# A change to a kernel

A Trainium2 kernel in raw Bass. Each change is traced through the code before it is run; then its result is given, and at the end why.

## The inputs

From the reference program:

~~~python
D_MODEL = 1024
BATCH = 1
SEQ = 512
DEPTH = 2
DEC_BATCH = 8
DEC_SEQ = 16
PAST_LEN = 256
CHUNK = 64
N_HEADS = 8
HEAD_DIM = 64
ATT_W = N_HEADS * HEAD_DIM
IDX_HEADS = 4
IDX_DIM = 64
TOPK_MAX = 256
CONV_W = 512
CONV_K = 3
D_FF = 2816
Q_BLOCK = 64
ROPE_THETA = 10000.0
EPS = 1e-6
NEG = -1e30
IDX_SCALE = (IDX_DIM ** -0.5) * (IDX_HEADS ** -0.5)
IN_SIZES = (ATT_W, ATT_W, ATT_W, IDX_HEADS * IDX_DIM, IDX_DIM, IDX_HEADS, CONV_W, CONV_W, CONV_W, 2 * D_MODEL)
W_IN_COLS = sum(IN_SIZES)
kernel_name = 'dsa_shortconv_macaron_stream_step'
_drawn_inputs = setup_inputs
def setup_inputs(seed: int = 0) -> dict:
    key = jax.random.key(seed)
    ks = jax.random.split(key, 20)
    f = jnp.float32
    def w(k, shape, fan_in):
        return jax.random.normal(k, shape, f) * (fan_in ** -0.5)
    def gain(k, shape):
        return 1.0 + 0.01 * jax.random.normal(k, shape, f)
    return {
        'x_prompt': jax.random.normal(ks[0], (BATCH, SEQ, D_MODEL), f),
        'x_sample': jax.random.normal(ks[1], (DEC_BATCH, DEC_SEQ, D_MODEL), f),
        'cache_k': jax.random.normal(ks[2], (DEPTH, DEC_BATCH, PAST_LEN, N_HEADS, HEAD_DIM), f),
        'cache_v': jax.random.normal(ks[3], (DEPTH, DEC_BATCH, PAST_LEN, N_HEADS, HEAD_DIM), f),
        'cache_kidx': jax.random.normal(ks[4], (DEPTH, DEC_BATCH, PAST_LEN, IDX_DIM), f),
        'state_conv': jax.random.normal(ks[5], (DEPTH, DEC_BATCH, CONV_K - 1, CONV_W), f),
        'ffn1_norm': gain(ks[6], (DEPTH, D_MODEL)),
        'ffn1_up': w(ks[7], (DEPTH, D_MODEL, 2 * D_FF), D_MODEL),
        'ffn1_down': w(ks[8], (DEPTH, D_FF, D_MODEL), D_FF),
        'mix_norm': gain(ks[9], (DEPTH, D_MODEL)),
        'w_in': w(ks[10], (DEPTH, D_MODEL, W_IN_COLS), D_MODEL),
        'conv_w': w(ks[11], (DEPTH, CONV_K, CONV_W), CONV_K),
        'w_branch': w(ks[12], (DEPTH, ATT_W + CONV_W, D_MODEL), ATT_W),
        'w_out': w(ks[13], (DEPTH, D_MODEL, D_MODEL), D_MODEL),
        'ffn2_norm': gain(ks[14], (DEPTH, D_MODEL)),
        'ffn2_up': w(ks[15], (DEPTH, D_MODEL, 2 * D_FF), D_MODEL),
        'ffn2_down': w(ks[16], (DEPTH, D_FF, D_MODEL), D_FF),
        'final_norm': gain(ks[17], (D_MODEL,)),
    }
def setup_inputs(seed=0):
    import zlib
    import numpy as np
    out = dict(_drawn_inputs(seed))
    spreads = {}
    factors = {'ffn1_norm': 4.025,
     'ffn2_norm': 51.784,
     'final_norm': 188.797,
     'mix_norm': 3.648,
     'cache_k': 3.185,
     'cache_v': 4.357}
    for name, (base, spread) in spreads.items():
        noise = np.random.default_rng([zlib.crc32(name.encode()), seed]).standard_normal(out[name].shape)
        drawn = base * np.exp(spread * noise) if base else spread * noise
        out[name] = __import__('jax').numpy.asarray(drawn.astype(out[name].dtype))
    for name, factor in factors.items():
        out[name] = (out[name] * factor).astype(out[name].dtype)
    return out
~~~

## The kernel

This version passes the check below. Parts that the changes do not touch are left out, as marked.

~~~python
from contextlib import ExitStack
import numpy as np
import concourse.bass as bass
from concourse import mybir
D_MODEL, SEQ, DEPTH, STREAMS, NEW, PAST = 1024, 512, 2, 8, 16, 256
HEADS, HD, ATT_W = 8, 64, 512
IDX_HEADS, CONV_W, D_FF = 4, 512, 2816
EPS = 1e-6
TOP_PROMPT = min(256, SEQ // 4)
TOP_STREAM = min(256, (PAST + NEW) // 4)
P = 128
T = SEQ + STREAMS * NEW
# ... lines 13 to 18 left out
AB = ATT_W // P
CB = CONV_W // P
FFN_TILES = 2 * FB + KB * len(GROUPS)
Q_AT, V_AT = 3, 3 + 2 * AB + 1
PROJ = V_AT + KB // 2 + 3 * CB
PROJ_RES = 3 + 2 * AB + 1 + 3 * CB
MIX_TILES = PROJ + 3 * KB + KB
FFN1_AT, MIX_AT, FFN2_AT = 0, FFN_TILES, FFN_TILES + MIX_TILES
GATE_AT = MIX_AT + PROJ
OUT_AT = GATE_AT + 3 * KB
TILES = 2 * FFN_TILES + MIX_TILES
MIX_RES, GATE_RES = FFN_TILES, FFN_TILES + PROJ_RES
OUT_RES, FFN2_RES = GATE_RES + 2 * KB, GATE_RES + 3 * KB
RESULTS = FFN2_RES + FFN_TILES
ALL_TILES = DEPTH * TILES
# ... lines 34 to 36 left out
IDX_UNITS = [(t, h) for t in (3, 2, 1) for h in range(IDX_HEADS)] + [(4, h) for h in range(IDX_HEADS)]
# ... lines 38 to 42 left out
for _b in range(STREAMS):
# ... lines 44 to 46 left out
GROUP_OF, _g = [], -1
for _kind, _a, _ in ATT_UNITS:
    _g += 1 if _kind == "stream" or _a % 2 == 0 else 0
    GROUP_OF.append(_g)
PROMPT_BEFORE = [sum(k == "prompt" for k, _, _ in ATT_UNITS[:u]) for u in range(NU)]
# ... lines 52 to 58 stand in the diff
LATE_CONV = 3 * CB - EARLY_CONV
PIECES = [[] for _ in range(NU + 3)]
for _i in range(LATE_CONV * KB):
    PIECES[_i * (NU + 1) // (LATE_CONV * KB)].append(divmod(_i, KB))
F = mybir.dt.float32
R = mybir.dt.float32r
# ... lines 65 to 68 left out
def build(nc, wts, x_in, gains_in, cos_in, sin_in, ident_in, bmask_in, convw_in, state_in,
          kcache_in, vcache_in, kidx_in, y_out, k_out, v_out, ki_out, conv_out):
    ctx = ExitStack()
    with ctx:
        spot = [(nc.sbuf_base + 31) // 32 * 32]
        def at(name, shape, dt, offset):
            return nc.alloc_sbuf_tensor_at(name, shape, dt, offset=offset)
# ... lines 76 to 83 left out
        g_hi, g_hi_at = new("g_hi", [P, KB, T], R)
        g_lo, g_lo_at = new("g_lo", [P, KB, T], R)
        w_raw, _ = new("w_raw", [P, 2, KB * P])
        w_hi, _ = new("w_hi", [P, 2, KB * P], R)
        w_lo, _ = new("w_lo", [P, 2, KB * P], R)
# ... lines 89 to 96 left out
        m_hi, mix_at = new("m_hi", [P, KB, T], R)
        m_lo, _ = new("m_lo", [P, KB, T], R)
        part = 4 * T
# ... lines 100 to 112 left out
        q_diag = at("q_diag", [P, 2, AB, P], F, sq_at)
        v_lo_part = at("v_lo_part", [P, 2, P], F, sq_at + 4 * 2 * AB * P)
        cache_words = AB * KEYS + 2 * ATT_W
        caches, cache_at = new("caches", [P, 2, cache_words])
        k_cache = [caches[:, i, 0:AB * KEYS].rearrange("p (c n) -> p c n", c=AB) for i in range(2)]
        v_cache = [caches[:, i, AB * KEYS:] for i in range(2)]
        wiT = at("wiT", [P, T], F, cache_at)
        scores = at("scores", [P, 9 * P], F, cache_at)
        s_scores = at("s_scores", [P, SLOTS], F, cache_at + 4 * 9 * P)
        ki_cache = at("ki_cache", [P, 4, PAST], F, cache_at + 4 * cache_words)
        qi_diag = at("qi_diag", [P, 2, 4, P], F, cache_at + 4 * cache_words + 16 * PAST)
        assert 9 * P + SLOTS <= cache_words and 4 * PAST + 8 * P <= cache_words
        tmp, _ = new("tmp", [P, 3, T])
        prob, prob_at = new("prob", [P, 2, 4 * P])
        bmask_f = at("bmask_f", [P, P], F, prob_at)
        prob3 = at("prob3", [P, 4 * P], F, mix_at + 10 * part)
        pT = [at("pT0", [P, 4, 2, P], R, g_lo_at + 4096), at("pT1", [P, 4, 2, P], R, mix_at + 8 * part)]
        probs = [prob[:, 0, :], prob[:, 1, :], prob3[:, :]]
        s_mask, _ = new("s_mask", [P, KEYS], B16)
        bmask, _ = new("bmask", [P, P], B16)
        ident, _ = new("ident", [P, P])
        ident_b, _ = new("ident_b", [P, P], B16)
        spread, _ = new("spread", [P, 2, HEADS, NEW], B16)
        ones, _ = new("ones", [P, 1])
        gains, _ = new("gains", [P, (3 * DEPTH + 1) * KB])
        gain, _ = new("gain", [P, KB])
        convw, _ = new("convw", [P, CB, 3])
        state, _ = new("state", [P, CB, STREAMS, 2])
        tails, _ = new("tails", [P, CB, 2 + 2 * STREAMS])
# ... lines 142 to 159 left out
        class Signal:
            def __init__(self, name, per_layer, ahead=0):
                self.sem = ctx.enter_context(nc.semaphore(name))
                self.per_layer, self.ahead = per_layer, ahead
            def count(self, L, k):
                return L * self.per_layer + (k + self.ahead)
# ... lines 166 to 169 left out
        hi_ready = Signal("hi_ready", TILES)
        lo_ready = Signal("lo_ready", TILES)
        tile_done = Signal("tile_done", TILES)
        evacuated = Signal("evacuated", RESULTS, 2)
# ... lines 174 to 197 left out
        layer_in = Signal("layer_in", 48)
# ... lines 199 to 202 left out
        idx_products = Signal("idx_products", 16)
        relu_done = Signal("relu_done", 16)
        idx_added = Signal("idx_added", 16)
        scores_ready = Signal("scores_ready", 1)
        top_found = Signal("top_found", NROUNDS)
# ... lines 208 to 214 stand in the diff
        q_diag_cleared = Signal("q_diag_cleared", 1)
        q_placed = Signal("q_placed", STREAMS)
        cache_in = [Signal(f"cache_in{i}", 16 * STREAMS) for i in range(2)]
        logits_done = Signal("logits_done", NU)
# ... lines 219 to 232 left out
        o_kept = Signal("o_kept", NG)
# ... lines 234 to 249 left out
        def _(sp):
            for j in range(KB):
                if j in (0, 3):
                    s = j // 3
                    sp.dma_start(w_raw[:, s, :], wts[s]).then_inc(raw_in[s], 16)
                sp.dma_start(x[:, j, :], x_in[:, j, :]).then_inc(x_landed[j], 16)
            for dst, src in ((ident[:, :], ident_in), (bmask_f[:, :], bmask_in)):
                sp.dma_start(dst, src).then_inc(consts_in, 16)
            for dst, src in ((cos_t[:, :], cos_in), (sin_t[:, :], sin_in)):
                sp.dma_start(dst, src).then_inc(tables_in.sem, 16)
            with sp.Fori(0, ALL_TILES // 2) as i:
                for s in range(2):
                    sp.wait_ge(lo_ready.sem, 2 * i + (s + 1))
# ... lines 263 to 273 stand in the diff
                whi, wlo = w_hi[:, s, c * P:(c + 1) * P], w_lo[:, s, c * P:(c + 1) * P]
                for n, (w, a) in enumerate(((whi, rhs_hi), (whi, rhs_lo), (wlo, rhs_hi))):
                    for half in range(2):
                        ins = nc.tensor.matmul(out[:, half, :], w, a[:, half * HALF:(half + 1) * HALF],
                                               start=first and n == 0, stop=last and n == 2)
                return ins
            def linear(L, n, m, s, hi, lo, blocks=KB, before_last=None, out=None, after_block=None):
                out = res(s) if out is None else out
                pe.wait_ge(evacuated.sem, evacuated.count(L, m - 1))
                pe.wait_ge(lo_ready.sem, lo_ready.count(L, n + 1))
# ... lines 284 to 290 left out
            def first_linear(L, n, m, p):
                s = n % 2
                pe.wait_ge(evacuated.sem, evacuated.count(L, m - 1))
                pe.wait_ge(lo_ready.sem, lo_ready.count(L, n + 1))
# ... lines 295 to 300 left out
            def value_tile(L, j):
                n = MIX_AT + V_AT + j
                pe.wait_ge(lo_ready.sem, lo_ready.count(L, n + 1))
# ... lines 304 to 391 left out
            def turn(L, u):
# ... lines 393 to 398 left out
                for c in range(blocks_of(u)):
                    src = strips[:, b % 2, :] if kind == "stream" and c == 2 else probs[u % 3][:, c * P:(c + 1) * P]
# ... lines 401 to 429 left out
            with pe.Fori(0, DEPTH) as L:
# ... lines 431 to 447 left out
                pe.wait_ge(evacuated.sem, evacuated.count(L, m - 1))
                for part_ in range(2):
                    pe.wait_ge(lo_ready.sem, lo_ready.count(L, n + 1))
# ... lines 451 to 464 left out
                pe.wait_ge(layer_in.sem, layer_in.count(L, 48))
# ... lines 466 to 468 left out
                pe.wait_ge(relu_done.sem, relu_done.count(L, len(IDX_UNITS)))
                pe.wait_ge(evacuated.sem, evacuated.count(L, m - 1))
# ... lines 471 to 477 left out
                pe.wait_ge(evacuated.sem, evacuated.count(L, m))
                for step in range(NU + 3):
                    if step < NU:
                        logits(L, step)
                    for tile, c in PIECES[step]:
                        n, m = CONV_AT + EARLY_CONV + tile, CONV_RES + EARLY_CONV + tile
                        if c == 0:
                            pe.wait_ge(evacuated.sem, evacuated.count(L, m))
                            pe.wait_ge(lo_ready.sem, lo_ready.count(L, n + 1))
                        ins = passes(res(0), n % 2, c, h_hi[:, c, :], h_lo[:, c, :], c == 0, c == KB - 1)
                        if c == KB - 1:
                            ins.then_inc(tile_done.sem, 1)
                    if 0 <= step - 2 < NU:
                        turn(L, step - 2)
# ... lines 492 to 501 stand in the diff
                            for c in range(KB):
                                ins = passes(res(s), ring, c, h_hi[:, c, :], h_lo[:, c, :], c == 0, c == KB - 1)
                            ins.then_inc(tile_done.sem, 1)
                        ring = (3 * j2 + 2) % 2
                        pe.wait_ge(o_att_lo.sem, o_att_lo.count(L, AB))
                        pe.wait_ge(lo_ready.sem, lo_ready.count(L, GATE_AT + 3 + 3 * j2 + 6 * jj))
                        pe.wait_ge(mixed.sem, mixed.count(L, 3 * j2 + 6 * jj))
                        for part_ in range(2):
                            for c in range(AB):
                                b = part_ * AB + c
                                ins = passes(bank[:, 2 * part_:2 * part_ + 2, 0:HALF], ring, b,
                                             g_hi[:, b, :], g_lo[:, b, :], c == 0, c == AB - 1)
                        ins.then_inc(tile_done.sem, 1)
                with pe.Fori(0, KB // 2) as i:
# ... lines 516 to 525 left out
        def _(act):
            def split(L, k, i=0, step=2):
                s = k % 2
                act.wait_ge(tile_done.sem, L * TILES + (k - 1) + (step * i))
                act.wait_ge(raw_in[s], L * (8 * TILES) + 16 * (k // 2 + 1) + (8 * step) * i)
                nc.scalar.activation(w_hi[:, s, :], w_raw[:, s, :], ACT.Copy).then_inc(hi_ready.sem, 1)
            def norm_block(L, p, j):
                nc.scalar.activation(h_hi[:, j, :], x[:, j, :], ACT.Copy,
                                     scale=gain[:, j:j + 1]).then_inc(h_hi_done.sem, 1)
# ... lines 535 to 540 left out
            def closing(L, n0, m0, p):
                for j in range(KB):
                    split(L, n0 + j + 2)
                    act.wait_ge(evacuated.sem, evacuated.count(L, m0 + j + 1))
                    norm_block(L, p, j)
                root(L, p)
            def ffn(L, f, n0, m0):
                done = 0
                for g, nb in enumerate(GROUPS):
                    with act.Fori(0, nb) as i:
                        split(L, n0 + 2, i)
                        act.wait_ge(evacuated.sem, evacuated.count(L, m0 + 1 + 2 * i))
                        nc.scalar.activation(tmp[:, 1, :], tmp[:, 0, :], ACT.Silu).then_inc(silu_done.sem, 1)
                        split(L, n0 + 3, i)
                        act.wait_ge(evacuated.sem, evacuated.count(L, m0 + 2 + 2 * i))
                        nc.scalar.activation(g_hi[:, i, :], tmp[:, 2, :], ACT.Copy).then_inc(g_hi_done.sem, 1)
# ... lines 557 to 564 left out
            def relu(L, u):
                n = IDX_COLS[IDX_UNITS[u][0]]
                act.wait_ge(idx_products.sem, idx_products.count(L, u + 1))
# ... lines 568 to 576 left out
            def place_qi(L, h):
                if h >= 2:
                    act.wait_ge(idx_products.sem, idx_products.count(L, 12 + h - 1))
                src = qiT[64 * (h % 2):64 * (h % 2) + 64, h // 2, SEQ:T].rearrange(
# ... lines 581 to 590 left out
            def place_q(L, b):
                if b >= 2:
                    act.wait_ge(logits_done.sem, logits_done.count(L, 5 * (b - 2) + 1))
                for par in range(2):
                    dst = q_diag[64 * par:64 * par + 64, b % 2, :, :].rearrange("p c n -> p (c n)")
                    dst = diagonal(dst, 16 * par, P + 2 * NEW, AB)
                    src = qT[64 * par:64 * par + 64, :, SEQ + NEW * b:SEQ + NEW * (b + 1)]
# ... lines 598 to 611 left out
            def take_turned(L, u):
                kind, b, _ = ATT_UNITS[u]
                nb, k = blocks_of(u), PROMPT_BEFORE[u]
                if kind == "stream":
                    if b:
                        act.wait_ge(pv_done.sem, pv_done.count(L, u - 4))
                    to = pT_s[:, 0:nb * P]
                else:
                    if k >= 2:
                        act.wait_ge(pv_done.sem, pv_done.count(L, unit_of_prompt(k - 2) + 1))
                    to = pT[k % 2][:, 0:nb, 0, :]
                act.wait_ge(turned.sem, turned.count(L, u + 1))
                src = turn_bank[:, 0:nb * P]
                if kind == "prompt":
                    src = src.rearrange("p (c q) -> p c q", q=P)
                nc.scalar.activation(to, src, ACT.Copy).then_inc(pT_hi.sem, 1)
            def split_kq(L, h):
# ... lines 629 to 633 left out
                nc.scalar.activation(q_both[lane, h % 2, :], qT[lane, h // 2, 0:SEQ], ACT.Copy).then_inc(kq_hi.sem, 1)
            def split_v(L, h):
# ... lines 636 to 638 left out
                nc.scalar.activation(v_both[h % 2][:, :, at_:at_ + 64], v_sb[:, 0:4, h * HD:(h + 1) * HD],
                                     ACT.Copy).then_inc(v_hi.sem, 1)
            def take_v_lo(L, u):
# ... lines 642 to 647 left out
                src = out_banks[GROUP_OF[u] % 2].rearrange("p (a two q) -> p a two q", a=2, two=2)
                nc.scalar.activation(v_lo_part[mine:mine + 64, :, :], src[other:other + 64, :, 0, :],
                                     ACT.Copy).then_inc(v_lo_out.sem, 1)
            act.dma_start(gains[:, :], gains_in).then_inc(gains_landed, 16)
            def first_split(s):
                act.wait_ge(raw_in[s], 16)
                nc.scalar.activation(w_hi[:, s, :], w_raw[:, s, :], ACT.Copy).then_inc(hi_ready.sem, 1)
# ... lines 655 to 662 left out
            with act.Fori(0, DEPTH) as L:
                ffn(L, 0, FFN1_AT, 0)
                act.dma_start(convw[:, :, :], convw_in[L]).then_inc(layer_in.sem, 16)
                act.dma_start(state[:, :, :, :], state_in[L]).then_inc(layer_in.sem, 16)
                act.dma_start(ki_cache[:, :, :], kidx_in[L]).then_inc(layer_in.sem, 16)
# ... lines 668 to 670 left out
                def swap_halves():
# ... lines 672 to 676 left out
                    src = res(m % 2)
                    scale = HD ** -0.5 if 3 <= turns < 3 + AB else 1.0
                    for quarter in range(4):
                        to, from_ = 32 * (quarter ^ 1), 32 * (quarter % 2 if ki else quarter)
                        ins = nc.scalar.activation(halves(tmp[to:to + 32, turns % 2, :]), src[from_:from_ + 32],
                                                   ACT.Copy, scale=scale)
                    if ki:
                        nc.scalar.activation(halves(wiT[64:64 + IDX_HEADS, :]), src[64:64 + IDX_HEADS],
                                             ACT.Copy).then_inc(swapped.sem, 1)
# ... lines 686 to 691 stand in the diff
                        act.wait_ge(evacuated.sem, evacuated.count(L, m + 1))
                        nc.scalar.activation(tails[:, ct, 0:2], tmp[:, 1, SEQ - 2:SEQ], ACT.Copy)
                        nc.scalar.activation(
# ... lines 695 to 703 stand in the diff
                        qi_hi(L, 1)
                    if n == MIX_AT + 4:
                        act.wait_ge(roped.sem, roped.count(L, 3))
                        nc.scalar.activation(ki_hi[:, :], kiT[:, :], ACT.Copy).then_inc(idx_hi.sem, 1)
                    if n == MIX_AT + Q_AT + 2:
                        for u in range(8):
                            relu(L, u)
                    if n == MIX_AT + Q_AT + 3:
# ... lines 712 to 721 left out
                for what in (["rope"] * 3 + ["half", "rope"] + ["rope"] * (2 * AB - 1) + ["v"] * (KB // 2)
                             + ["conv"] * EARLY_CONV):
                    turn_of(n)
                    if n == MIX_AT + V_AT:
                        act.wait_ge(idx_products.sem, idx_products.count(L, len(IDX_UNITS)))
# ... lines 727 to 748 left out
                for step in range(NU + 4):
# ... lines 750 to 753 left out
                    if step < NU:
                        kind, b, _ = ATT_UNITS[step]
                        exps(L, step)
                        if kind == "stream" and b + 1 < STREAMS:
# ... lines 758 to 762 left out
                    if step % 5 == 4 and step // 5 + 2 < STREAMS:
                        act.wait_ge(pv_done.sem, pv_done.count(L, 5 * (step // 5) + 1))
                        load_cache(L, step // 5 + 2)
                    for tile, c in PIECES[step] if step < NU + 3 else []:
# ... lines 767 to 772 stand in the diff
                act.dma_start(cos_t[:, :], cos_in).then_inc(tables_in.sem, 16)
                act.wait_ge(o_kept.sem, o_kept.count(L, NG))
                act.dma_start(sin_t[:, :], sin_in).then_inc(tables_in.sem, 16)
                for c in range(AB):
                    nc.scalar.activation(g_hi[:, c, :], qT[:, c, :], ACT.Copy).then_inc(o_att_hi.sem, 1)
                act.wait_ge(stored.sem, stored.count(L, 48))
                with act.Fori(0, KB // 2) as jj:
                    for j2 in range(2):
                        for s in range(2):
                            split(L, GATE_AT + 3 * j2 + s + 2, jj, 6)
                            act.wait_ge(evacuated.sem, evacuated.count(L, GATE_RES + 1 + 2 * j2 + s + 4 * jj))
                            nc.scalar.activation(tmp[:, s, :], tmp[:, s, :], ACT.Sigmoid).then_inc(gate_done.sem, 1)
                        split(L, GATE_AT + 3 * j2 + 4, jj, 6)
                        act.wait_ge(mixed.sem, mixed.count(L, 3 * j2 + 3 + 6 * jj))
                        nc.scalar.activation(m_hi[:, 2 * jj + j2, :], tmp[:, 2, :], ACT.Copy).then_inc(m_hi_done.sem, 1)
# ... lines 788 to 795 left out
        def _(dve):
            def leave(L, n, m, s, out, scaled_by, factor=None):
                dve.wait_ge(tile_done.sem, tile_done.count(L, n + 1))
                if factor is None:
                    ins = nc.vector.tensor_tensor(halves(out), res(s), halves(scaled_by), ALU.mult)
                else:
                    ins = nc.vector.scalar_tensor_tensor(out=halves(out), in0=res(s), scalar=factor,
                                                         in1=halves(scaled_by), op0=ALU.mult, op1=ALU.mult)
                ins.then_inc(evacuated.sem, 1)
# ... lines 805 to 807 left out
            def norm_block(L, p, j):
                dve.wait_ge(h_hi_done.sem, h_hi_done.count(L, (p - 1) * KB + j + 1))
                nc.vector.scalar_tensor_tensor(out=h_lo[:, j, :], in0=x[:, j, :], scalar=gain[:, j:j + 1],
                                               in1=h_hi[:, j, :].bitcast(F), op0=ALU.mult,
                                               op1=ALU.subtract).then_inc(h_ready.sem, 1)
                dve.wait_ge(sq_done.sem, sq_done.count(L, (p - 1) * KB + j + 1))
                nc.vector.tensor_tensor(acc[:, :], acc[:, :], sq[:, :], ALU.add).then_inc(acc_done.sem, 1)
            def reciprocal_root(L, p):
# ... lines 816 to 818 left out
                nc.vector.tensor_scalar(mean, bank[:, 2, 0:TT], 1.0 / D_MODEL, EPS,
                                        ALU.mult, ALU.add).then_inc(mean_done.sem, 1)
# ... lines 821 to 823 left out
                nc.vector.tensor_tensor(step, r_tok[:, :], r_tok[:, :], ALU.mult).then_inc(newton.sem, 1)
                dve.wait_ge(newton.sem, newton.count(L, k + 2))
                nc.vector.tensor_tensor(step, step, mean, ALU.mult).then_inc(newton.sem, 1)
                dve.wait_ge(newton.sem, newton.count(L, k + 3))
                nc.vector.tensor_scalar(step, step, -0.5, 1.5, ALU.mult, ALU.add).then_inc(newton.sem, 1)
                dve.wait_ge(newton.sem, newton.count(L, k + 4))
                nc.vector.tensor_tensor(r_tok[:, :], r_tok[:, :], step, ALU.mult).then_inc(newton.sem, 1)
                dve.wait_ge(newton.sem, newton.count(L, k + 5))
                nc.vector.tensor_tensor(tmp[:, 2, :].rearrange("p (t q) -> p t q", t=TT),
                                        ident[:, :].unsqueeze(1).to_broadcast([P, TT, P]),
                                        r_tok[:, :].unsqueeze(2).to_broadcast([P, TT, P]),
                                        ALU.mult).then_inc(diag_done.sem, 1)
# ... lines 836 to 848 left out
            def ffn(L, f, n0, m0):
                done = 0
                for g, nb in enumerate(GROUPS):
# ... lines 852 to 866 left out
                    if g < len(GROUPS) - 1:
                        with dve.Fori(0, KB // 2) as i:
                            for s in range(2):
                                dve.wait_ge(tile_done.sem, tile_done.count(L, n0 + s + 1 + 2 * i))
                                xb = x[:, 2 * i + s, :]
                                nc.vector.scalar_tensor_tensor(out=halves(xb), in0=res(s), scalar=0.5,
                                                               in1=halves(xb), op0=ALU.mult,
                                                               op1=ALU.add).then_inc(evacuated.sem, 1)
# ... lines 875 to 882 left out
            def add_head(L, u):
# ... lines 884 to 886 left out
                weight = wi[:, t, h:h + 1]
# ... lines 888 to 914 left out
            def masks_from_scores(L):
# ... lines 916 to 925 left out
                nc.vector.tensor_scalar(s_mask[:, PAST:KEYS], lowest, -2e38, MASK, ALU.is_gt,
                                        ALU.mult).then_inc(masks_ready.sem, 1)
            def rope_result(L, m, out, turns, factor, between):
                rows = slice(0, 64) if turns == 2 else slice(0, P)
                other = tmp[:, turns % 2, :]
                dve.wait_ge(swapped.sem, swapped.count(L, turns + 1))
                x_, o_, c_ = res(m % 2)[rows], halves(out[rows, :]), halves(cos_t[rows, :])
                if factor is None:
                    ins = nc.vector.tensor_tensor(o_, x_, c_, ALU.mult)
                else:
                    ins = nc.vector.scalar_tensor_tensor(out=o_, in0=x_, scalar=factor, in1=c_,
                                                         op0=ALU.mult, op1=ALU.mult)
                if turns == 2:
                    ins = nc.vector.tensor_tensor(halves(out[64:P, :]), x_, c_, ALU.mult)
                ins.then_inc(evacuated.sem, 1)
                if between:
                    between()
# ... lines 943 to 965 stand in the diff
                                        axis=AX, op=ALU.max, negate=True).then_inc(max_done.sem, 1)
            def normalise(L, u):
                dve.wait_ge(exp_done.sem, exp_done.count(L, u + 1))
                nc.vector.reciprocal(inv[:, u % 3:u % 3 + 1], total[:, u % 3:u % 3 + 1]).then_inc(inv_done.sem, 1)
                kind, b, _ = ATT_UNITS[u]
                n = unit_columns(u)
                if kind == "stream":
                    n, strip = PAST, strips[:, b % 2, :]
                    if b >= 2:
                        dve.wait_ge(turned.sem, turned.count(L, u - 10 + 1))
                        nc.vector.memset(strip[:, NEW * (b - 2):NEW * (b - 1)], 0.0)
# ... lines 977 to 981 left out
                nc.vector.tensor_scalar(p_, p_, inv[:, u % 3:u % 3 + 1], None, ALU.mult).then_inc(prob_done.sem, 1)
            def keep_out(L, u):
# ... lines 984 to 992 left out
                else:
# ... lines 994 to 998 left out
                    nc.vector.tensor_tensor(o, got[lane, :, 0, :], v_lo_part[lane, :, :], ALU.add).then_inc(o_summed.sem, 1)
                    dve.wait_ge(o_summed.sem, o_summed.count(L, k + 1))
                    ins = nc.vector.tensor_tensor(o, got[lane, :, 1, :], o, ALU.add)
                ins.then_inc(o_kept.sem, 1)
            def pT_lo(L, u):
                nb, k = blocks_of(u), PROMPT_BEFORE[u]
                dve.wait_ge(pT_hi.sem, pT_hi.count(L, u + 1))
                nc.vector.tensor_tensor(pT[k % 2][:, 0:nb, 1, :], turn_bank[:, 0:nb * P].rearrange("p (c q) -> p c q", q=P),
                                        pT[k % 2][:, 0:nb, 0, :].bitcast(F), ALU.subtract).then_inc(pT_split.sem, 1)
            def lo_kq(L, h):
# ... lines 1009 to 1013 left out
                nc.vector.tensor_tensor(q_both[other, h % 2, :], qT[lane, h // 2, 0:SEQ],
                                        q_both[lane, h % 2, :].bitcast(F), ALU.subtract).then_inc(kq_split.sem, 1)
            def lo_v(L, h):
                dve.wait_ge(v_hi.sem, v_hi.count(L, h + 1))
                at_, to = 64 * (h % 2), 64 - 64 * (h % 2)
                nc.vector.tensor_tensor(v_both[h % 2][:, :, to:to + 64], v_sb[:, 0:4, h * HD:(h + 1) * HD],
                                        v_both[h % 2][:, :, at_:at_ + 64].bitcast(F), ALU.subtract).then_inc(v_split.sem, 1)
            nc.vector.memset(ones[:, :], 1.0).then_inc(evacuated.sem, 1)
            nc.vector.memset(inv[:, :], 1.0).then_inc(evacuated.sem, 1)
            nc.vector.memset(neg_max[:, :], 0.0).then_inc(mixed.sem, 1)
            dve.wait_ge(evacuated.sem, 2)
# ... lines 1025 to 1035 left out
            with dve.Fori(0, DEPTH) as L:
# ... lines 1037 to 1053 left out
                def scale_sin():
                    nc.vector.tensor_tensor(halves(sin_t[:, :]), halves(sin_t[:, :]), bank[:, 2:4, 0:HALF],
                                            ALU.mult).then_inc(tables_scaled.sem, 1)
# ... lines 1057 to 1071 left out
                nc.vector.tensor_tensor(ki_lo[:, :], kiT[:, :], ki_hi[:, :].bitcast(F),
                                        ALU.subtract).then_inc(idx_split.sem, 1)
                def take_wi():
                    dve.wait_ge(turned_wi.sem, turned_wi.count(L, 1))
                    nc.vector.scalar_tensor_tensor(
# ... lines 1077 to 1079 left out
                        op0=ALU.mult, op1=ALU.mult).then_inc(wi_ready.sem, 1)
# ... lines 1081 to 1093 left out
                nc.vector.tensor_tensor(own, own, bmask[:, :], ALU.add).then_inc(scores_ready.sem, 1)
# ... lines 1095 to 1106 left out
                dve.wait_ge(roped.sem, roped.count(L, 3 + 2 * AB))
                nc.vector.memset(strips[:, :, :], 0.0)
                r2 = cos_t
                nc.vector.tensor_tensor(r2[:, :], r[:, :], r[:, :], ALU.mult).then_inc(r2_done.sem, 1)
                n = MIX_AT + V_AT
                n += KB // 2
                dve.wait_ge(tile_done.sem, tile_done.count(L, n))
                for t in range(TT):
                    ins = nc.vector.tensor_scalar(v_sb[:, t, :], value_banks[t], r_tok[:, t:t + 1], None, ALU.mult)
                    if t == 0:
                        ins.then_inc(evacuated.sem, 1)
                ins.then_inc(v_scaled.sem, 1)
                m += 1
                def conv_result(n, m, s):
# ... lines 1121 to 1144 stand in the diff
                    for _ in range(2 if (n - 1 - CONV_AT) % 3 == 0 else 1):
                        if k < NROUNDS:
                            choose_round(L, k)
                            k += 1
                    if k == NROUNDS:
                        k += 1
                        masks_from_scores(L)
                for step in range(NU + 4):
# ... lines 1153 to 1162 left out
                        lo_kq(L, step // 5 + 1)
                    if step < NU and step % 5 == 4 and step // 5 + 1 < HEADS:
                        lo_v(L, step // 5 + 1)
                    if step - 4 in LAST_OF:
                        keep_out(L, step - 4)
# ... lines 1168 to 1173 stand in the diff
                                            ALU.subtract).then_inc(o_att_lo.sem, 1)
                with dve.Fori(0, KB // 2) as jj:
                    for j2 in range(2):
                        for s in range(2):
                            leave(L, GATE_AT + 3 * j2 + s + 6 * jj, 0, s, tmp[:, s, :], r[:, :])
                        dve.wait_ge(gate_done.sem, gate_done.count(L, 2 * j2 + 2 + 4 * jj))
                        dve.wait_ge(tile_done.sem, tile_done.count(L, GATE_AT + 3 * j2 + 3 + 6 * jj))
                        nc.vector.tensor_tensor(halves(tmp[:, 0, :]), bank[:, 0:2, 0:HALF], halves(tmp[:, 0, :]),
                                                ALU.mult).then_inc(mixed.sem, 1)
                        nc.vector.tensor_tensor(halves(tmp[:, 1, :]), bank[:, 2:4, 0:HALF], halves(tmp[:, 1, :]),
                                                ALU.mult).then_inc(mixed.sem, 1)
                        dve.wait_ge(mixed.sem, mixed.count(L, 3 * j2 + 2 + 6 * jj))
                        nc.vector.tensor_tensor(tmp[:, 2, :], tmp[:, 0, :], tmp[:, 1, :], ALU.add).then_inc(mixed.sem, 1)
                        dve.wait_ge(m_hi_done.sem, m_hi_done.count(L, j2 + 1 + 2 * jj))
                        nc.vector.tensor_tensor(m_lo[:, 2 * jj + j2, :], tmp[:, 2, :],
                                                m_hi[:, 2 * jj + j2, :].bitcast(F), ALU.subtract).then_inc(m_ready.sem, 1)
                closing(L, OUT_AT, OUT_RES, 2, 1.0)
                ffn(L, 1, FFN2_AT, FFN2_RES)
            dve.wait_ge(spread_done.sem, spread_done.count(DEPTH, 0))
            for j in range(KB):
                nc.vector.scalar_tensor_tensor(out=halves(x[:, j, :]), in0=halves(x[:, j, :]),
                                               scalar=gain[:, j:j + 1], in1=bank[:, 2:4, 0:HALF],
                                               op0=ALU.mult, op1=ALU.mult).then_inc(y_scaled, 1)
# ... lines 1197 to 1233 left out
    for L in range(DEPTH):
# ... lines 1235 to 1263 left out
    for L in range(DEPTH):
# ... lines 1265 to 1296 left out
        args.append(nc.dram_tensor(name, v_.shape, F, kind="ExternalInput").ap())
    for name, shape in outs.items():
        args.append(nc.dram_tensor(name, shape, F, kind="ExternalOutput").ap())
# ... lines 1300 to 1312 left out
~~~

## The check

Each version is built for the chip and then run in the instruction-level simulator with its race detector on. The run must end, and the outputs must be finite and agree with the reference within bounds. A version can fail by a data race, a semaphore race, a deadlock, NaN or inf, wrong values, a read of memory that it has not written, or a refusal by the build. The simulator fills memory that was never written with NaN and refuses most reads of bytes that still belong to an earlier tile. The race detector takes semaphore waits and drains, with what follows from them, as order. Queue order serves between TensorE's matmuls and transposes, except in the row-tile case below; on another engine it does not order a compute instruction's write after an earlier compute instruction's read, whatever the distance. It also counts as data races, when nothing orders them, two engines on one PSUM bank and 32-partition quadrant, reads included; two matmuls from different row tiles of one tiling mode into one bank and quadrant; and two Pool instructions in which different Q7 cores both read or both write the same 16 partitions, the cores being counted from each operand's start partition. A wait on an engine's compute instruction covers its earlier compute instructions. Most reads of SBUF or PSUM bytes last written under another tensor's name are refused, padding included.

## Change 1, to the kernel above

~~~diff
--- before.py
+++ after.py
@@ -52,7 +52,7 @@
 LAST_OF = [u for u in range(NU) if u == NU - 1 or GROUP_OF[u + 1] != GROUP_OF[u]]
 NG = len(LAST_OF)
 CONV_AT, CONV_RES = GATE_AT - 3 * CB, GATE_RES - 3 * CB
-assert TILES % 2 == RESULTS % 2 == MIX_AT % 2 == MIX_RES % 2 == CONV_AT % 2 == CONV_RES % 2 == 0
+assert GATE_AT % 2 == TILES % 2 == RESULTS % 2 == MIX_AT % 2 == MIX_RES % 2 == CONV_AT % 2 == CONV_RES % 2 == 0
 EARLY_CONV = 6
 SPREAD_AFTER = 4
 BEFORE_V = 5
@@ -208,7 +208,8 @@
         top_taken = Signal("top_taken", NROUNDS)
         own_found = Signal("own_found", 1)
         masks_ready = Signal("masks_ready", 1)
-        conv_step = Signal("conv_step", 8 * CB)
+        conv_step = Signal("conv_step", 7 * CB)
+        conv_gated = Signal("conv_gated", CB)
         tails_kept = Signal("tails_kept", CB)
         o_conv_hi = Signal("o_conv_hi", CB)
         o_conv_lo = Signal("o_conv_lo", CB)
@@ -263,11 +264,50 @@
                     sp.dma_start(w_raw[:, s, :], wts[2 * i + (s + 2)]).then_inc(raw_in[s], 16)
         @block.gpsimd
         def _(pool):
-            with pool.Fori(0, ALL_TILES // 2 + 1) as i:
-                for s in range(2):
-                    pool.wait_ge(hi_ready.sem, 2 * i + (s + 1))
-                    nc.gpsimd.tensor_tensor(w_lo[:, s, :], w_raw[:, s, :], w_hi[:, s, :].bitcast(F),
-                                            ALU.subtract).then_inc(lo_ready.sem, 1)
+            def low(L, k, i=0):
+                pool.wait_ge(hi_ready.sem, hi_ready.count(L, k + 1) + 2 * i)
+                s = k % 2
+                nc.gpsimd.tensor_tensor(w_lo[:, s, :], w_raw[:, s, :], w_hi[:, s, :].bitcast(F),
+                                        ALU.subtract).then_inc(lo_ready.sem, 1)
+            def convolve(L, ct):
+                u, y = tmp[:, 1, :], tmp[:, 2, :]
+                us = u[:, SEQ:T].rearrange("p (b t) -> p b t", t=NEW)
+                ys = y[:, SEQ:T].rearrange("p (b t) -> p b t", t=NEW)
+                w = [convw[:, ct, i:i + 1] for i in range(3)]
+                st = state[:, ct, :, :]
+                if ct == 0:
+                    pool.wait_ge(layer_in.sem, layer_in.count(L, 48))
+                else:
+                    pool.wait_ge(o_conv_lo.sem, o_conv_lo.count(L, ct))
+                pool.wait_ge(evacuated.sem, evacuated.count(L, CONV_RES + 3 * ct + 2))
+                nc.gpsimd.tensor_scalar(y, u, w[2], None, ALU.mult).then_inc(conv_step.sem, 1)
+                steps = [(y[:, 1:SEQ], u[:, 0:SEQ - 1], w[1], 1), (ys[:, :, 1:NEW], us[:, :, 0:NEW - 1], w[1], 1),
+                         (y[:, 2:SEQ], u[:, 0:SEQ - 2], w[0], 2), (ys[:, :, 0:1], st[:, :, 1:2], w[1], 1),
+                         (ys[:, :, 2:NEW], us[:, :, 0:NEW - 2], w[0], 3), (ys[:, :, 0:2], st[:, :, 0:2], w[0], 5)]
+                for out, src, weight, after in steps:
+                    pool.wait_ge(conv_step.sem, conv_step.count(L, 7 * ct + after))
+                    nc.gpsimd.scalar_tensor_tensor(out=out, in0=src, scalar=weight, in1=out, op0=ALU.mult,
+                                                   op1=ALU.add).then_inc(conv_step.sem, 1)
+            def gate_conv(L, ct):
+                pool.wait_ge(conv_step.sem, conv_step.count(L, 7 * ct + 7))
+                pool.wait_ge(evacuated.sem, evacuated.count(L, CONV_RES + 3 * ct + 3))
+                nc.gpsimd.tensor_tensor(tmp[:, 2, :], tmp[:, 0, :], tmp[:, 2, :], ALU.mult).then_inc(conv_gated.sem, 1)
+            with pool.Fori(0, DEPTH) as L:
+                with pool.Fori(0, CONV_AT // 2) as i:
+                    for k in range(2):
+                        low(L, k, i)
+                for k in range(3):
+                    low(L, CONV_AT + k)
+                for ct in range(CB):
+                    low(L, CONV_AT + 3 * ct + 3)
+                    convolve(L, ct)
+                    low(L, CONV_AT + 3 * ct + 4)
+                    gate_conv(L, ct)
+                    low(L, CONV_AT + 3 * ct + 5)
+                low(L, GATE_AT + 3)
+                with pool.Fori(0, (TILES - GATE_AT - 4) // 2) as i:
+                    for k in range(2):
+                        low(L, GATE_AT + 4 + k, i)
         @block.tensor
         def _(pe):
             def passes(out, s, c, rhs_hi, rhs_lo, first, last):
@@ -492,10 +532,11 @@
                     if 0 <= step - 3 < NU:
                         weigh(L, step - 3)
                 with pe.Fori(0, KB // 2) as jj:
-                    pe.wait_ge(o_kept.sem, o_kept.count(L, NG))
                     pe.wait_ge(evacuated.sem, evacuated.count(L, GATE_RES))
                     for j2 in range(2):
                         for s in range(2):
+                            if s:
+                                pe.wait_ge(o_kept.sem, o_kept.count(L, NG))
                             pe.wait_ge(evacuated.sem, evacuated.count(L, GATE_RES - 1 + 2 * j2 + s + 4 * jj))
                             ring = (3 * j2 + s) % 2
                             pe.wait_ge(lo_ready.sem, lo_ready.count(L, GATE_AT + 1 + 3 * j2 + s + 6 * jj))
@@ -686,6 +727,9 @@
                     else:
                         ins.then_inc(swapped.sem, 1)
                     turns += 1
+                def conv_hi(ct):
+                    act.wait_ge(conv_gated.sem, conv_gated.count(L, ct + 1))
+                    nc.scalar.activation(g_hi[:, AB + ct, :], tmp[:, 2, :], ACT.Copy).then_inc(o_conv_hi.sem, 1)
                 def conv_result(n, m):
                     ct, what = divmod(n - CONV_AT, 3)
                     if what == 1:
@@ -695,9 +739,8 @@
                             tails[:, ct, 2:].rearrange("p (b t) -> p b t", t=2),
                             tmp[:, 1, SEQ:T].rearrange("p (b t) -> p b t", t=NEW)[:, :, NEW - 2:NEW],
                             ACT.Copy).then_inc(tails_kept.sem, 1)
-                    if what == 2:
-                        act.wait_ge(evacuated.sem, evacuated.count(L, m + 1))
-                        nc.scalar.activation(g_hi[:, AB + ct, :], tmp[:, 0, :], ACT.Copy).then_inc(o_conv_hi.sem, 1)
+                    if what == 0 and ct:
+                        conv_hi(ct - 1)
                 def turn_of(n):
                     if n == MIX_AT + 2:
                         qi_hi(L, 0)
@@ -767,6 +810,7 @@
                         if c == KB - 1:
                             split(L, CONV_AT + EARLY_CONV + tile + 2)
                             conv_result(CONV_AT + EARLY_CONV + tile, CONV_RES + EARLY_CONV + tile)
+                conv_hi(CB - 1)
                 act.wait_ge(tails_kept.sem, tails_kept.count(L, CB))
                 act.dma_start(conv_out[L], tails[:, :, :]).then_inc(tails_stored.sem, 16)
                 act.wait_ge(o_conv_lo.sem, o_conv_lo.count(L, CB))
@@ -943,23 +987,6 @@
                 nc.vector.tensor_tensor(other, other, sin_t[:, :], ALU.mult).then_inc(sin_done.sem, 1)
                 dve.wait_ge(sin_done.sem, sin_done.count(L, turns + 1))
                 nc.vector.tensor_tensor(out, out, other, ALU.add).then_inc(roped.sem, 1)
-            def convolve(L, ct):
-                u, y = tmp[:, 1, :], tmp[:, 2, :]
-                us = u[:, SEQ:T].rearrange("p (b t) -> p b t", t=NEW)
-                ys = y[:, SEQ:T].rearrange("p (b t) -> p b t", t=NEW)
-                w = [convw[:, ct, i:i + 1] for i in range(3)]
-                st = state[:, ct, :, :]
-                nc.vector.tensor_scalar(y, u, w[2], None, ALU.mult).then_inc(conv_step.sem, 1)
-                steps = [(y[:, 1:SEQ], u[:, 0:SEQ - 1], w[1], 1), (ys[:, :, 1:NEW], us[:, :, 0:NEW - 1], w[1], 1),
-                         (y[:, 2:SEQ], u[:, 0:SEQ - 2], w[0], 2), (ys[:, :, 0:1], st[:, :, 1:2], w[1], 1),
-                         (ys[:, :, 2:NEW], us[:, :, 0:NEW - 2], w[0], 3), (ys[:, :, 0:2], st[:, :, 0:2], w[0], 5)]
-                for out, src, weight, after in steps:
-                    dve.wait_ge(conv_step.sem, conv_step.count(L, 8 * ct + after))
-                    nc.vector.scalar_tensor_tensor(out=out, in0=src, scalar=weight, in1=out, op0=ALU.mult,
-                                                   op1=ALU.add).then_inc(conv_step.sem, 1)
-                dve.wait_ge(conv_step.sem, conv_step.count(L, 8 * ct + 7))
-                nc.vector.tensor_tensor(y, y, r[:, :], ALU.mult).then_inc(conv_step.sem, 1)
-                dve.wait_ge(conv_step.sem, conv_step.count(L, 8 * ct + 8))
             def row_max(L, u):
                 dve.wait_ge(logits_done.sem, logits_done.count(L, u + 1))
                 nc.vector.tensor_reduce(out=neg_max[:, u % 3:u % 3 + 1], in_=logit_banks[u % 3][:, 0:unit_columns(u)],
@@ -1121,24 +1148,25 @@
                     ct, what = divmod(n - CONV_AT, 3)
                     if what == 0:
                         if ct:
-                            dve.wait_ge(o_conv_lo.sem, o_conv_lo.count(L, ct))
+                            dve.wait_ge(conv_gated.sem, conv_gated.count(L, ct))
                         else:
                             dve.wait_ge(r2_done.sem, r2_done.count(L, 1))
                         leave(L, n, m, s, tmp[:, 0, :], r2[:, :])
                     elif what == 1:
                         if ct:
+                            conv_lo(ct - 1)
                             dve.wait_ge(tails_kept.sem, tails_kept.count(L, ct))
                         dve.wait_ge(tile_done.sem, tile_done.count(L, n + 1))
                         dve.wait_ge(evacuated.sem, evacuated.count(L, m))
                         nc.vector.tensor_tensor(halves(tmp[:, 1, :]), res(s), halves(tmp[:, 0, :]),
                                                 ALU.mult).then_inc(evacuated.sem, 1)
-                        dve.wait_ge(evacuated.sem, evacuated.count(L, m + 1))
-                        convolve(L, ct)
                     else:
-                        leave(L, n, m, s, tmp[:, 0, :], tmp[:, 2, :])
-                        dve.wait_ge(o_conv_hi.sem, o_conv_hi.count(L, ct + 1))
-                        nc.vector.tensor_tensor(g_lo[:, AB + ct, :], tmp[:, 0, :], g_hi[:, AB + ct, :].bitcast(F),
-                                                ALU.subtract).then_inc(o_conv_lo.sem, 1)
+                        dve.wait_ge(evacuated.sem, evacuated.count(L, m))
+                        leave(L, n, m, s, tmp[:, 0, :], r[:, :])
+                def conv_lo(ct):
+                    dve.wait_ge(o_conv_hi.sem, o_conv_hi.count(L, ct + 1))
+                    nc.vector.tensor_tensor(g_lo[:, AB + ct, :], tmp[:, 2, :], g_hi[:, AB + ct, :].bitcast(F),
+                                            ALU.subtract).then_inc(o_conv_lo.sem, 1)
                 for _ in range(EARLY_CONV):
                     conv_result(n, m, m % 2)
                     n, m = n + 1, m + 1
@@ -1168,6 +1196,7 @@
                     for tile, c in PIECES[step] if step < NU + 3 else []:
                         if c == KB - 1:
                             conv_result(CONV_AT + EARLY_CONV + tile, CONV_RES + EARLY_CONV + tile, 0)
+                conv_lo(CB - 1)
                 for c in range(AB):
                     dve.wait_ge(o_att_hi.sem, o_att_hi.count(L, c + 1))
                     nc.vector.tensor_tensor(g_lo[:, c, :], qT[:, c, :], g_hi[:, c, :].bitcast(F),
~~~

### Trace

1. Hunks in order.
 - The assert gains `GATE_AT % 2`.
 - `conv_step` falls from 8 to 7 per block; `conv_gated` is new, CB per layer.
 - The Pool program becomes a per-layer schedule: `low` per tile, with `convolve` and `gate_conv` between them on `tmp[:, 0..2]`, `convw` and `state`.
 - PE: the `o_kept` wait moves from the head of the gate loop to just before each s = 1 tile.
 - ACT: the copy into `g_hi[:, AB + ct]` reads `tmp[:, 2]` after `conv_gated`, at the next block's what = 0; a last `conv_hi(CB - 1)` follows the steps.
 - DVE: `convolve` is removed, what = 2 scales by r into `tmp[:, 0]`, and `conv_lo` is split out, with a last call after the steps.

2. Constants. KB = 8, AB = CB = 4, V_AT = 12, PROJ = 12 + 4 + 12 = 28. CONV_AT is asserted even, so GATE_AT = CONV_AT + 12 is even. The new assert holds.

3. Does `low` visit every tile once, in order? Write C for CONV_AT. The first loop covers 0..C-1, then C, C+1, C+2. Block 0 does C+3, C+4, C+5; block 3 does C+12, C+13, C+14, which is GATE_AT+2. Then GATE_AT+3, and the last loop takes GATE_AT+4 to TILES-1, an even count. So `lo_ready` rises by TILES per layer, in order. `s = k % 2` is right because every base is even.

4. The old loop ran `ALL_TILES // 2 + 1` pairs, two tiles more. Does anything need the missing two? SP waits `2 * i + (s + 1)`, at most ALL_TILES. PE waits `lo_ready.count(L, n + 1)`, also at most ALL_TILES. The last two splits raise `hi_ready` with no waiter, so nothing in the printed code starves.

5. Ring safety. Pool overwrites `w_lo[s]` for tile k after `hi_ready` k+1; the ACT split behind it waited `tile_done` k-1, so tile k-2 is finished on PE. SP refills `w_raw[s]` only after `lo_ready`. Both orders survive the rewritten loop.

6. Operands. `tensor_scalar`, `scalar_tensor_tensor` and `tensor_tensor` on Pool see only SBUF: `tmp`, `convw`, `state`. No PSUM operand reaches Pool, which the Trainium skill's PSUM page forbids. Pointer scalars are `[P, 1]` fp32. The Trainium skill does not list the scalar-tensor form for this engine, so some build risk stays. All operands start at partition 0 and span 128, so each Q7 core meets only its own 16.

7. Inside `convolve`, are dependent writes ordered? Increment 1 is the full multiply; 2 is `y[1:SEQ]`; 3 is `ys[1:NEW]`; 4 is `y[2:SEQ]`; 5 is `ys[0:1]`; 6 is `ys[2:NEW]`; 7 is `ys[0:2]`. Waits are 1, 1, 2, 1, 3, 5. The `y[2:SEQ]` step waits 2, its overlap. `ys[2:NEW]` waits 3. `ys[0:2]` waits 5, covering both earlier writers of columns 0 and 1. `gate_conv` waits 7·ct + 7. With seven increments per block, block 3 ends at 28 = 7·CB, so layer 1 starts correctly.

8. First trip, ct = 0. Pool waits `layer_in` 48, so `convw` and `state` have landed, and `evacuated` CONV_RES + 2, so u is in `tmp[:, 1]`. That DVE increment also follows DVE's earlier uses of `tmp`. Writing `tmp[:, 2]` is thus after the DVE part; the only printed older PE use is the diagonal from the norm, whose PE side sits in left-out lines. The removed code wrote `tmp[:, 2]` at this same point behind DVE's own waits, which the `evacuated` increment carries over to Pool.

9. Middle trip, ct = 1: who could still be using the three slices?
 - `tmp[:, 0]`: DVE at what = 0 waits `conv_gated` 1, so Pool's gate read is over. At what = 2 it waits `evacuated` count m, so its own read at what = 1 is finished before the slice is rewritten.
 - `tmp[:, 1]`: DVE calls `conv_lo(0)` first. That waits `o_conv_hi` 1, which follows `conv_gated` 1, which follows all of Pool's u reads. `tails_kept` covers ACT.
 - `tmp[:, 2]`: Pool waits `o_conv_lo` 1, after DVE's read, which itself waited ACT's copy.
 No slice is reused early.

10. Does the three-engine chain close on itself? Take gate(ct-1). Before it Pool needs `low(C+3ct+1)`, whose split ACT makes in iteration C+3ct-1; that split wants tile C+3ct-1 done, and its `low` ran in the previous block or the opening three. `gate_conv(ct-1)` wants result 3ct-1 evacuated, which DVE does before waiting `conv_gated` ct. ACT waits for the gate only in iteration C+3ct, one tile later than the split it must supply. DVE's `conv_lo(ct-1)` at what = 1 wants ACT's copy from what = 0. `convolve(ct)` then wants that and result 3ct+1. Every arrow points to an earlier tile.

11. Late tiles: 6 tiles of 8 pieces over 41 steps, about 7 steps a tile. Tile 6 (ct = 2, what = 0) makes ACT wait for gate 1. That needs `low(C+7)`, split by ACT at tile C+5, the last early tile, so it is already issued. Tile 9 needs gate 2, hence split C+10 from tile C+8 and DVE's result 8, several steps back. The early split's exact line is left out, but either position relative to `conv_result` satisfies this.

12. Last trip. `low(C+13)` is split at tile C+11, then gate 3, ACT's `conv_hi(3)`, DVE's `conv_lo(3)`, and ACT's `o_conv_lo` CB wait. Pool's `low(GATE_AT+2)` waits for the gate loop's first split, after those. `low(GATE_AT)` already ran as C+12, so PE's first gate tile is fed. No cycle appears.

13. Moved `o_kept` wait. The first gate tile now writes `res(0)` while attention results may still be being read. Is `res(0)` shared with them? Late conv pieces write `res(0)` throughout the attention steps, so those two banks are not attention's. `evacuated` GATE_RES guards the last conv result. The s = 1 tile waits `o_kept`, and the branch tile writing all four banks comes after it. ACT keeps its own `o_kept` wait before reloading sin.

14. Consumers of `g_hi`/`g_lo[AB + ct]`: PE waits `o_att_lo`, raised by DVE after `conv_lo(3)`, which waited ACT's `o_conv_hi`. Layer 1's reload of `convw` and `state` is issued by ACT after `conv_hi(3)`, hence after Pool's reads. DVE's gate `leave` into `tmp[:, 0]` follows `conv_lo(3)` in the same way.

15. Values. Old: out = res·(y·r). New: `tmp[:, 0]` = res·r, then times y. The same product apart from rounding.

16. Weighing. No printed line yields a fault. The riskiest new access is Pool's write of `tmp[:, 2]` while ACT and DVE may still read the previous block's output; `pool.wait_ge(o_conv_lo.sem, o_conv_lo.count(L, ct))` closes it. Residual risk lies in the Pool instruction's acceptance by the build and in left-out users of `tmp`. The forecast is a pass.

Verdict before the run: it passes the check (chance of passing: 82 in 100).

### Result

The version was refused by the build.

~~~text
ValueError: I-221: Engine Pool is invalid for TensorScalarPtr instruction. Must be DVE. A scalar_tensor_tensor runs only on the Vector engine (DVE), and the compiler refuses the program. Use nc.vector.scalar_tensor_tensor
  line 1329, in kernel: build(nc, *args)
  line 265, in build: @block.gpsimd
  line 303, in _: convolve(L, ct)
  line 289, in convolve: nc.gpsimd.scalar_tensor_tensor(out=out, in0=src, scalar=weight, in1=out, op0=ALU.mult,
~~~

## Trying a fix

The build refuses `nc.gpsimd.scalar_tensor_tensor` in `convolve`, reached from `@block.gpsimd`: that fused multiply and add exists only on the Vector engine. Step 6 of the trace only named the scalar-tensor form as a build risk. Change 1 moved the six fused steps to Pool unchanged. The `tensor_scalar` just before them was issued without complaint, and the remaining Pool calls are `tensor_tensor`. To keep the convolution on Pool, the repair must supply each product and each sum as separate instructions, with a place for the product. `tmp[:, 0, :]` is free for that: its last reader is the what = 1 product, whose increment Pool awaits as CONV_RES + 3·ct + 2. The next writer is DVE's what = 2 `leave`, which must then wait for the convolution. Counts become 1 + 4 products + 6 sums = 11 per block. A new SBUF tile would instead rest on left-out space totals. No other printed Pool call has this form.

~~~diff
--- before.py
+++ after.py
@@ -209,5 +209,5 @@
         own_found = Signal("own_found", 1)
         masks_ready = Signal("masks_ready", 1)
-        conv_step = Signal("conv_step", 7 * CB)
+        conv_step = Signal("conv_step", 11 * CB)
         conv_gated = Signal("conv_gated", CB)
         tails_kept = Signal("tails_kept", CB)
@@ -274,4 +274,6 @@
                 us = u[:, SEQ:T].rearrange("p (b t) -> p b t", t=NEW)
                 ys = y[:, SEQ:T].rearrange("p (b t) -> p b t", t=NEW)
+                z = tmp[:, 0, :]
+                zs = z[:, SEQ:T].rearrange("p (b t) -> p b t", t=NEW)
                 w = [convw[:, ct, i:i + 1] for i in range(3)]
                 st = state[:, ct, :, :]
@@ -282,13 +284,19 @@
                 pool.wait_ge(evacuated.sem, evacuated.count(L, CONV_RES + 3 * ct + 2))
                 nc.gpsimd.tensor_scalar(y, u, w[2], None, ALU.mult).then_inc(conv_step.sem, 1)
-                steps = [(y[:, 1:SEQ], u[:, 0:SEQ - 1], w[1], 1), (ys[:, :, 1:NEW], us[:, :, 0:NEW - 1], w[1], 1),
-                         (y[:, 2:SEQ], u[:, 0:SEQ - 2], w[0], 2), (ys[:, :, 0:1], st[:, :, 1:2], w[1], 1),
-                         (ys[:, :, 2:NEW], us[:, :, 0:NEW - 2], w[0], 3), (ys[:, :, 0:2], st[:, :, 0:2], w[0], 5)]
-                for out, src, weight, after in steps:
-                    pool.wait_ge(conv_step.sem, conv_step.count(L, 7 * ct + after))
-                    nc.gpsimd.scalar_tensor_tensor(out=out, in0=src, scalar=weight, in1=out, op0=ALU.mult,
-                                                   op1=ALU.add).then_inc(conv_step.sem, 1)
+                steps = [(z, u, w[1]), (y[:, 1:SEQ], z[:, 0:SEQ - 1], None),
+                         (ys[:, :, 1:NEW], zs[:, :, 0:NEW - 1], None),
+                         (z, u, w[0]), (y[:, 2:SEQ], z[:, 0:SEQ - 2], None),
+                         (ys[:, :, 2:NEW], zs[:, :, 0:NEW - 2], None),
+                         (zs[:, :, 0:1], st[:, :, 1:2], w[1]), (ys[:, :, 0:1], zs[:, :, 0:1], None),
+                         (zs[:, :, 0:2], st[:, :, 0:2], w[0]), (ys[:, :, 0:2], zs[:, :, 0:2], None)]
+                for after, (out, src, weight) in enumerate(steps):
+                    pool.wait_ge(conv_step.sem, conv_step.count(L, 11 * ct + after + 1))
+                    if weight is None:
+                        ins = nc.gpsimd.tensor_tensor(out, out, src, ALU.add)
+                    else:
+                        ins = nc.gpsimd.tensor_scalar(out, src, weight, None, ALU.mult)
+                    ins.then_inc(conv_step.sem, 1)
             def gate_conv(L, ct):
-                pool.wait_ge(conv_step.sem, conv_step.count(L, 7 * ct + 7))
+                pool.wait_ge(conv_step.sem, conv_step.count(L, 11 * ct + 11))
                 pool.wait_ge(evacuated.sem, evacuated.count(L, CONV_RES + 3 * ct + 3))
                 nc.gpsimd.tensor_tensor(tmp[:, 2, :], tmp[:, 0, :], tmp[:, 2, :], ALU.mult).then_inc(conv_gated.sem, 1)
@@ -1163,4 +1171,5 @@
                     else:
                         dve.wait_ge(evacuated.sem, evacuated.count(L, m))
+                        dve.wait_ge(conv_step.sem, conv_step.count(L, 11 * ct + 11))
                         leave(L, n, m, s, tmp[:, 0, :], r[:, :])
                 def conv_lo(ct):
~~~

Pool now issues only `tensor_scalar` and `tensor_tensor`, in a chain where each step awaits the one before. DVE's new wait needs `low` of tile C+3·ct+3, split by ACT one tile earlier, so no cycle appears. Wait: the count is 1 + 10 steps, 11 in all, so the products number four and the sums six. Risks are `tensor_scalar` on Pool being refused later in the build and a second fault in the change's schedule hidden so far; a pass is likelier. Chance of passing: 77 in 100.

The patched version passed the check.

The run confirms that `tensor_scalar` and `tensor_tensor` pass the build on Pool and that outputs agree; the patched version was not run on a chip. The patch cures the fault and keeps the convolution on Pool. It gives up an overlap: DVE can no longer write the what = 2 result into `tmp[:, 0]` while Pool convolves. Some waits in the chain, such as between the sums into `y[:, 1:SEQ]` and `ys[:, :, 1:NEW]`, are more order than needed.

## Why change 1 failed

The rule that decides the case is one of instruction form, and it comes from the build's message: a fused `scalar_tensor_tensor` belongs to DVE alone, whatever memory its operands lie in. Before the change the same taps stood under `nc.vector.scalar_tensor_tensor`, which kept them within that rule. The refusal comes while the kernel is being built, so the failing version's order and values were never tested.

On a chip. The build refuses this version, so no program exists and nothing reaches a chip.

The trace in hindsight. Step 6 went wrong. It listed `scalar_tensor_tensor` with `tensor_scalar` and `tensor_tensor` as if one check served all three, and tested only memory space, the shape and dtype of the scalars, and partitions. It noted that "some build risk stays" and left the question open. Step 16 then ranked a `tmp[:, 2]` race as the riskiest access and put the operation second, as residual risk. Its "No printed line yields a fault" is false, and the forecast of a pass fell with it.

The printed code gave a warning. In the passing kernel every printed `scalar_tensor_tensor` is `nc.vector`, and the only printed Pool arithmetic is `nc.gpsimd.tensor_tensor(w_lo[:, s, :], ...`. The change therefore brought two instruction forms to Pool with no printed precedent there. One of them, `tensor_scalar`, was accepted in the patched version, so a missing precedent is no proof of refusal. It should still have made a refusal by the build the leading failure and lowered the chance well below 82.

The counts in steps 2 to 5, 7, 10 and 11 hold on recount. Their conclusions about order were not run in the failing version; the patched version passed with seven increments per block turned into eleven and with one more DVE wait.

To carry over. When a change moves compute to another engine, check each instruction form, not only its operands, against what that engine accepts. A fused `scalar_tensor_tensor` is refused on Pool, whereas `tensor_tensor` was accepted there for this kernel's add, subtract and mult.
